# A change to a kernel

A Trainium2 kernel in raw Bass. Each change is traced through the code before it is run; then its result is given, and at the end why.

## The inputs

From the reference program:

~~~python
D_MODEL = 1024
BATCH = 1
SEQ = 128
DEPTH = 2
DEC_BATCH = 1
DEC_SEQ = 512
PAST_LEN = 128
GRID_W = 64
N_EVEN = (DEPTH + 1) // 2
N_ODD = DEPTH // 2
ADA_CHUNKS = 6
EPS = 1e-6
HY_WIDTH = D_MODEL // 2
HY_ORDER = 2
HY_BANDS = 16
HY_EMB = 1 + 2 * HY_BANDS
HY_FFN = 64
S5_WIDTH = D_MODEL // 2
S5_CH = 16
S5_GROUPS = S5_WIDTH // S5_CH
S5_P = 64
ML_WIDTH = D_MODEL
ML_HEADS = 8
ML_DH = ML_WIDTH // ML_HEADS
ML_CHUNK = 128
PK_HEADS = 8
PK_DQ = 256
PK_HALF = PK_DQ // 2
N_KEYS = 128
N_EXPERTS = N_KEYS * N_KEYS
PK_TOPK = 16
PEER_BLOCK = 128
kernel_name = 'hyena_s5_mlstm_peer_diffusion_step'
~~~

The reference program's inputs, by name, type and shape:

~~~text
x_prompt: float32 [1, 128, 1024]
x_sample: float32 [1, 512, 1024]
state_s5_re: float32 [1, 1, 2, 32, 64]
state_s5_im: float32 [1, 1, 2, 32, 64]
state_mlstm_C: float32 [1, 1, 2, 8, 128, 128]
state_mlstm_n: float32 [1, 1, 2, 8, 128]
state_mlstm_m: float32 [1, 1, 2, 8]
c: float32 [1, 1024]
c_ctx: float32 [1024]
norm_g: float32 [2, 2, 1024]
ada_w: float32 [2, 1024, 6144]
ada_b: float32 [2, 6144]
final_g: float32 [1024]
ev_w_in: float32 [1, 1024, 2048]
hy_conv_w: float32 [1, 3, 1536]
hy_conv_b: float32 [1, 1536]
hy_w1: float32 [1, 33, 64]
hy_b1: float32 [1, 64]
hy_w2: float32 [1, 64, 64]
hy_b2: float32 [1, 64]
hy_w3: float32 [1, 64, 2048]
hy_freq: float32 [1, 64]
hy_decay: float32 [1, 2048]
hy_bias: float32 [1, 2, 512]
s5_a_re: float32 [1, 2, 32, 64]
s5_a_im: float32 [1, 2, 32, 64]
s5_b_re: float32 [1, 2, 32, 64, 16]
s5_b_im: float32 [1, 2, 32, 64, 16]
s5_c_re: float32 [1, 2, 32, 16, 64]
s5_c_im: float32 [1, 2, 32, 16, 64]
s5_log_step: float32 [1, 2, 32]
s5_d: float32 [1, 512]
s5_glu_w: float32 [1, 512, 512]
s5_glu_b: float32 [1, 512]
ev_w_out: float32 [1, 1024, 1024]
od_w_in: float32 [1, 1024, 4128]
od_gate_b: float32 [1, 4, 8]
ml_conv_w: float32 [1, 3, 2048]
ml_conv_b: float32 [1, 2048]
ml_norm_g: float32 [1, 1024]
od_w_out: float32 [1, 1024, 1024]
pk_w_q: float32 [2, 1024, 2048]
pk_keys: float32 [2, 8, 2, 128, 128]
pk_u: float32 [2, 16384, 1024]
pk_v: float32 [2, 16384, 1024]
~~~

## The kernel

This version passes the check below. Parts that the changes do not touch are left out, as marked.

~~~python
import math
from contextlib import ExitStack, contextmanager
import numpy as np
import concourse.bass as bass
from concourse import mybir
F32 = mybir.dt.float32
U32 = mybir.dt.uint32
I32 = mybir.dt.int32
ALU = mybir.AluOpType
ACT = mybir.ActivationFunctionType
AX = mybir.AxisListType
P = 128
D = 1024
# ... lines 14 to 20 left out
HALF = 512
# ... lines 22 to 30 left out
class Line:
# ... lines 32 to 36 left out
    def count(self, ins):
        self.n += 1
        ins.then_inc(self.sem, 1)
        return self.n
# ... lines 41 to 46 left out
    def loop(self, start, stop, per):
        before, was = self.n, self.at
        assert isinstance(was, int)
        with self.eng.Fori(start, stop) as i:
            self.at, self.n = was + before + (i - start) * per, 0
            yield i
            assert self.n == per, (self.n, per)
        self.at, self.n = was + before + (stop - start) * per, 0
# ... lines 55 to 71 left out
def buf(ctx, nc, name, shape, dt=F32):
    return ctx.enter_context(nc.sbuf_tensor(numbered(name), shape, dt))
# ... lines 74 to 80 left out
def norm_modulate(nc, ps, X, H, HT, ident, mod, gain, layer, shift, scale):
    with stage(nc, "rows_in", "squared", "rooted", "dve_line", "h_ready", "turned",
               "copied") as (ctx, (rows_in, squared, rooted, dve_line, h_ready, turned, copied)):
# ... lines 84 to 97 left out
        def _(act):
# ... lines 99 to 102 left out
            act.wait_ge(dve_line, 2)
# ... lines 104 to 111 left out
        def _(dve):
            line = Line(dve, dve_line)
# ... lines 114 to 131 left out
                t, q = n // 2, n % 2
                if q == 0:
                    pe.wait_ge(h_ready, t + 1)
                if n >= 4:
                    pe.wait_ge(copied, n - 3)
                for k in range(4):
                    mm = pe.transpose(ps[:, (n % 4) * HALF + k * P:(n % 4) * HALF + (k + 1) * P],
                                      H[:, t, (4 * q + k) * P:(4 * q + k + 1) * P], ident[:])
                mm.then_inc(turned, 1)
HEADS = 8
TOPK = 16
SLOTS = HEADS * TOPK
CODES = 2 * HEADS
LOWEST = -3.0e38
DENSE_TILES = (2, 3, 4)
ROW_TILES = (0, 1)
ORDER = DENSE_TILES + ROW_TILES
ND, NR = len(DENSE_TILES), len(ROW_TILES)
DENSE = ND * P
KEYS_A_GROUP = 8
GROUPS_OF_KEYS = P // KEYS_A_GROUP
# ... lines 153 to 173 stand in the diff
def chunk_of_row(n):
    return next(c for c in range(P) if rows_by(c) > n)
def experts(nc, T, ps, X, mod, gates, ident, layer):
    names = [f"row_in{b}" for b in range(RING)]
# ... lines 178 to 189 stand in the diff
        row_in, block_in = rings[:RING], rings[RING:]
        gates_put, gates_got = (gates_put0, gates_put1), (gates_got0, gates_got1)
        H = buf(ctx, nc, "h_rows", [P, NR, D])
        HT = buf(ctx, nc, "h_dense_T", [P, KD, DENSE])
        blk = buf(ctx, nc, "blocks", [P, BLOCKS, D])
        shared = buf(ctx, nc, "shared", [P, 3 * 2 * D])
        cand = buf(ctx, nc, "sums", [P, HEADS, 2 * P])
        rest = buf(ctx, nc, "rest", [P, 4, 2 * P])
        top = buf(ctx, nc, "top_value", [P, NT, CODES, TOPK])
# ... lines 199 to 205 stand in the diff
        iota128 = buf(ctx, nc, "iota128", [P, P])
        e = buf(ctx, nc, "exp_score", [P, HEADS, TOPK])
        e_sum = buf(ctx, nc, "exp_sum", [P, HEADS])
        idx = buf(ctx, nc, "expert", [P, NR, SLOTS], U32)
        dots = buf(ctx, nc, "own_dots", [P, NR, SLOTS])
        act_w = buf(ctx, nc, "expert_weight", [P, NR, SLOTS])
# ... lines 212 to 221 stand in the diff
                     for h in (shared[:, 4 * D:5 * D], acc[:, 0, :])]
        second_hot = [h.rearrange("p (b n) -> p b n", n=P)
                      for h in (shared[:, 5 * D:6 * D], acc[:, 1, :])]
        staged = [shared[:, b * 2 * D:(b + 1) * 2 * D].rearrange("p (g t j) -> p g t j", t=BATCH,
                                                                j=KEYS_A_GROUP) for b in range(2)]
        gate_in = [shared[:, b * 3 * D:(b + 1) * 3 * D] for b in range(2)]
        gate_of = [g.rearrange("p (t j) -> p t j", j=KEYS_A_GROUP) for g in gate_in]
        g_row = cand[:, :, :].rearrange("p (g h) n -> p g (h n)", g=2)
        gain, scale, shift, junk = rows[:, 0, :], rows[:, 1:3, :], rows[:, 3:5, :], rows[:, 5, :]
        qc = [dense_act[:, 2 * c:2 * c + 2, :].rearrange("p b n -> p (b n)") for c in range(2)]
        at_f = rest[:, 0, :].rearrange("p (a s) -> p a s", a=2)
        pick = cand[:, :, :].rearrange("p h (k j) -> p h k j", j=TOPK)
        table_u, table_v = T[f"pk_u{layer}"], T[f"pk_v{layer}"]
        U, V, W = T[f"pk_u_turned{layer}"], table_v, T[f"pk_w_q{layer}"]
        batches = DENSE // BATCH
        def h_of(i):
            return rows[:, 6 + i, :] if i < ND else H[:, i - ND, :]
        def scores(c):
            return ps[:, (4 + 2 * (c % 2)) * HALF:(4 + 2 * (c % 2)) * HALF + NT * P].rearrange(
                "p (t n) -> p t n", t=NT)
        def hot(hots, n, count=1):
            at_ = n % (HOTS // 2)
# ... lines 244 to 250 stand in the diff
            for g in range(2):
                for dst, c in ((scale, 4), (shift, 3)):
                    sp.dma_start(dst[:, g, :], mod_row(mod, layer, g, c)).then_inc(rows_in, 16)
            def load(n, src):
                b = n % BLOCKS
                if n >= BLOCKS:
                    sp.wait_ge(block_used, n - BLOCKS + 1)
                sp.dma_start(blk[:, b, :], src).then_inc(block_in[b], 16)
            for c in range(CODES):
                load(c, W[c])
                if c == 1:
                    sp.dma_start(keys, T["pk_keys"][layer]).then_inc(keys_in, 16)
# ... lines 263 to 269 stand in the diff
                        sp.dma_start(gate_in[b], gates[b].rearrange("i t j -> i (t j)")
                                     ).then_inc(gates_got[b], 16)
                elif c % KEYS_A_GROUP == BLOCKS // 2 and c + KEYS_A_GROUP < P:
                    g = c // KEYS_A_GROUP + 1
                    sp.wait_ge(weighed, KEYS_A_GROUP * (g - 1))
                    sp.dma_start(gate_in[g % 2], gates[g].rearrange("i t j -> i (t j)")
                                 ).then_inc(gates_got[g % 2], 16)
                if c == 5 * KEYS_A_GROUP:
                    sp.wait_ge(g_free, 1)
                    for g in range(2):
                        sp.dma_start(g_row[:, g, :], mod_row(mod, layer, g, 5)).then_inc(g_in, 16)
                load(block_of_sums(c), V[c * P:(c + 1) * P, :])
                if c + AHEAD < P:
                    load(block_of_dots(c + AHEAD), U[c + AHEAD])
        @block.gpsimd
        def _(pool):
            pool.iota(iota16[:], pattern=[[1, TOPK]], base=0, channel_multiplier=0,
                      allow_small_or_imprecise_dtypes=True).then_inc(iota_done, 1)
            pool.iota(iota128[:], pattern=[[1, P]], base=0, channel_multiplier=0,
                      allow_small_or_imprecise_dtypes=True).then_inc(iota_done, 1)
            pool.wait_ge(iota_done, 2)
            for z in range(ND):
# ... lines 292 to 298 stand in the diff
                    pool.tensor_scalar(hot(first_hot, n), iota128[:],
                                       cols[:, z, 0, t:t + 1], None, ALU.is_equal
                                       ).then_inc(hot_first, 1)
            for x in range(NR):
                pool.wait_ge(idx_ready, x + 1)
                for n in range(2 * SLOTS):
                    table, r = (table_u, table_v)[n // SLOTS], 2 * SLOTS * x + n
                    if r % FREED == 0 and r + FREED > RING:
                        pool.wait_ge(row_used, r + FREED - RING)
                    pool.indirect_dma_start(
                        out=rows[:, r % RING, :], out_offset=None, in_=table,
                        in_offset=bass.IndirectOffsetOnAxis(
                            ap=idx[:, x, n % SLOTS:n % SLOTS + 1], axis=0),
                    ).then_inc(row_in[r % RING], 16)
        @block.scalar
        def _(act):
            def turned_out(n):
                i, half_ = n // 2, n % 2
                act.wait_ge(turned, n + 1)
                at_ = (6 + n % 2) * HALF
                out, t = (HT, i) if i < ND else (HTR, i - ND)
                act.activation(out[:, 4 * half_:4 * half_ + 4, t * P:(t + 1) * P],
                               ps[:, at_:at_ + HALF].rearrange("p (k c) -> p k c", k=4),
                               ACT.Copy).then_inc(ht_out, 1)
            def queries(c):
                act.wait_ge(block_used, c + 1)
                if c >= 2:
                    act.wait_ge(scored, c - 1)
                at_ = 2 * (c % 2) * HALF
                act.activation(qc[c % 2][:, 0:DENSE], ps[:, at_:at_ + DENSE], ACT.Copy)
                act.activation(qc[c % 2][:, DENSE:TOK], ps[:, at_ + HALF:at_ + HALF + NR * P],
                               ACT.Copy).then_inc(q_out, 1)
            def exponentials(i):
                act.wait_ge(exp_in, i + 1)
                act.activation(e[:], e[:], ACT.Exp).then_inc(exp_out, 1)
            def gelu(c):
                act.wait_ge(block_used, block_of_dots(c) + 1)
                if c >= AHEAD:
                    act.wait_ge(weighed, c - AHEAD + 1)
                act.activation(dense_act[:, c % AHEAD, :], dense_dots(c), ACT.Gelu_apprx_tanh
                               ).then_inc(dots_out, 1)
            def columns(z):
                act.wait_ge(cols_turned, z + 1)
                at_ = (4 + z % 2) * HALF
                act.activation(cols[:, z].rearrange("p a t -> p (a t)"), ps[:, at_:at_ + 3 * P],
                               ACT.Copy).then_inc(cols_out, 1)
            def first_hots(g):
# ... lines 346 to 348 left out
                act.wait_ge(cols_out, z + 1)
                for j in range(4):
                    ins = act.activation(hot(first_hot, 4 * g + j), iota128[:], ACT.Abs,
                                         bias=cols[:, z, 0, t + j:t + j + 1], scale=-1.0)
                ins.then_inc(distances, 1)
                act.wait_ge(distances, before(g) + 1)
                four = hot(first_hot, 4 * g, 4)
                act.activation(four, four, ACT.Relu, bias=iota128[:, 1:2], scale=-1.0
                               ).then_inc(hot_by_act, 1)
            def spread_tile(z):
                for g in range(z * P // 4, (z + 1) * P // 4):
                    if g + 2 < DENSE // 4 and by_act(g + 2):
# ... lines 361 to 363 left out
                        act.wait_ge(gates_put[k % 2], 16 * (k // 2))
                    act.wait_ge(spread, 4 * (g + 1))
                    at_ = (g % 4) * HALF
                    act.activation(staged[k % 2][:, :, 4 * part:4 * part + 4, :],
                                   ps[:, at_:at_ + HALF].rearrange("p (t g j) -> p g t j", t=4,
                                                                   j=KEYS_A_GROUP),
                                   ACT.Copy).then_inc(spread_out, 1)
                    if part == BATCH // 4 - 1:
                        act.wait_ge(spread_out, g + 1)
                        act.dma_start(gates[:, :, k * BATCH:(k + 1) * BATCH, :].rearrange(
                            "g i t j -> i g (t j)"), staged[k % 2].rearrange(
                                "p g t j -> p g (t j)")).then_inc(gates_put[k % 2], 16)
            for i, t in enumerate(ORDER):
                act.activation(junk, X[:, t, :], ACT.Square,
                               accum_out=ms[:, i:i + 1]).then_inc(squared, 1)
                act.wait_ge(squared, i + 1)
            act.wait_ge(ms_ready, 1)
            act.activation(root[:], ms[:], ACT.Sqrt).then_inc(rooted, 1)
            for n in range(2 * NT):
                turned_out(n)
            for c in range(CODES):
# ... lines 385 to 391 stand in the diff
            for g in range(2):
                if by_act(g):
# ... lines 394 to 404 stand in the diff
                        act.wait_ge(own_dots, x + 1)
                        act.activation(act_w[:, x, :], dots[:, x, :], ACT.Gelu_apprx_tanh
                                       ).then_inc(own_gelu, 1)
        @block.tensor
        def _(pe):
            def turn(n):
                i, half_ = n // 2, n % 2
                pe.wait_ge(h_ready, i + 1)
                if n >= 2:
                    pe.wait_ge(ht_out, n - 1)
                for k in range(4):
                    at_ = (6 + n % 2) * HALF + k * P
                    mm = pe.transpose(ps[:, at_:at_ + P],
                                      h_of(i)[:, (4 * half_ + k) * P:(4 * half_ + k + 1) * P],
                                      ident[:])
                mm.then_inc(turned, 1)
            def next_block(n):
                pe.wait_ge(block_in[n % BLOCKS], 16 * (n // BLOCKS + 1))
                return blk[:, n % BLOCKS, :]
            def queries(c):
                w = next_block(c)
                if c >= 2:
                    pe.wait_ge(q_out, c - 1)
                at_ = 2 * (c % 2) * HALF
                for k in range(KD):
                    lhs = w[:, k * P:(k + 1) * P]
                    pe.matmul(ps[:, at_:at_ + DENSE], lhs, HT[:, k, :],
# ... lines 432 to 435 left out
            def score(c):
                pe.wait_ge(q_out, c + 1)
                if c >= 2:
                    pe.wait_ge(score_used, c - 1)
                for i in range(NT):
                    mm = pe.matmul(scores(c)[:, i, :], qc[c % 2][:, i * P:(i + 1) * P],
                                   keys[:, c, :], start=True, stop=True)
                mm.then_inc(scored, 1)
            def chunk_dots(c):
                u = next_block(block_of_dots(c))
                if c >= 2:
                    pe.wait_ge(dots_out, c - 1)
                for k in range(KD):
                    mm = pe.matmul(dense_dots(c), u[:, k * P:(k + 1) * P], HT[:, k, :],
                                   start=(k == 0), stop=(k == KD - 1))
                mm.then_inc(block_used, 1)
            def columns(z):
                pe.wait_ge(cols_set, z + 1)
                if z >= 2:
                    pe.wait_ge(cols_out, z - 1)
                for a in range(3):
                    at_ = (4 + z % 2) * HALF + a * P
                    mm = pe.transpose(ps[:, at_:at_ + P], picked[:, z, a, :], ident[:])
                mm.then_inc(cols_turned, 1)
            def spread_tile(z):
                for g in range(z * P // 4, (z + 1) * P // 4):
                    if g >= 4:
# ... lines 463 to 468 stand in the diff
                    for j in range(4):
                        n, at_ = 4 * g + j, (g % 4) * HALF + j * P
                        pe.matmul(ps[:, at_:at_ + P], hot(second_hot, n), hot(first_hot, n),
                                  start=True, stop=True).then_inc(spread, 1)
            def chunk_sums(c):
                v = next_block(block_of_sums(c))
                pe.wait_ge(weighed, c + 1)
                for z in range(ND):
                    for half_ in range(2):
                        at_ = (2 * z + half_) * HALF
                        mm = pe.matmul(ps[:, at_:at_ + HALF], wt[:, c % WEIGHED, z * P:(z + 1) * P],
                                       v[:, half_ * HALF:(half_ + 1) * HALF],
                                       start=(c == 0), stop=(c == P - 1))
                mm.then_inc(block_used, 1)
            for n in range(2 * NT):
                turn(n)
            pe.wait_ge(ht_out, 2 * NT)
            pe.wait_ge(keys_in, 16)
            for c in range(CODES):
                queries(c)
# ... lines 489 to 502 stand in the diff
                if c + AHEAD < P:
                    chunk_dots(c + AHEAD)
        @block.vector
        def _(dve):
            line = Line(dve, dve_line)
            dve.wait_ge(squared, NT)
            line.then(dve.tensor_scalar(ms[:], ms[:], 1.0 / D, EPS, ALU.mult, ALU.add))
            dve.reciprocal(ms[:], ms[:]).then_inc(ms_ready, 1)
            dve.wait_ge(rows_in, 80)
            for g in range(2):
                line.count(dve.scalar_tensor_tensor(out=scale[:, g, :], in0=scale[:, g, :],
                                                    scalar=1.0, in1=gain, op0=ALU.add,
                                                    op1=ALU.mult))
            line.settle()
            dve.wait_ge(rooted, 1)
            for i, t in enumerate(ORDER):
                g = group_of(t)
                line.then(dve.scalar_tensor_tensor(out=h_of(i), in0=X[:, t, :],
                                                   scalar=root[:, i:i + 1], in1=scale[:, g, :],
                                                   op0=ALU.mult, op1=ALU.mult))
                dve.tensor_tensor(h_of(i), h_of(i), shift[:, g, :], ALU.add).then_inc(h_ready, 1)
            dve.wait_ge(h_ready, NT)
            dve.wait_ge(iota_done, 2)
# ... lines 526 to 534 left out
            def by_code(c):
                dve.wait_ge(scored, c + 1)
# ... lines 537 to 542 left out
                dve.sem_inc(score_used, 1)
# ... lines 544 to 546 left out
            def by_head_dense(h):
                for z in range(ND):
                    line.count(dve.tensor_tensor(
                        pick[:, z], pairs(z)[:, h, 0, :].unsqueeze(2).to_broadcast(wide[:1] + wide[2:]),
                        pairs(z)[:, h, 1, :].unsqueeze(1).to_broadcast(wide[:1] + wide[2:]), ALU.add))
                for step in range(4):
                    line.settle()
                    for z in range(ND):
# ... lines 555 to 557 left out
            def by_head(i):
# ... lines 559 to 561 left out
                line.count(dve.tensor_tensor(pick, pair[:, :, 0, :].unsqueeze(3).to_broadcast(wide),
                                             pair[:, :, 1, :].unsqueeze(2).to_broadcast(wide),
                                             ALU.add))
                yield
                for part in range(2):
                    for step in range(4):
                        line.settle()
                        for r in range(4):
                            h = 4 * part + r
                            line.count(search(step, cand[:, h, :], rest[:, r, :], best[:, h, :],
                                              at[:, h, :]))
                            yield
                yield from experts_of(i, best, at)
            def experts_of(i, best, at):
                pair = pairs(i)
                line.settle()
                dve.tensor_tensor(e[:], best, best[:, :, 0:1].to_broadcast([P, HEADS, TOPK]),
                                  ALU.subtract).then_inc(exp_in, 1)
                yield
                flat = at.rearrange("p h k -> p (h k)")
                dve.tensor_scalar(at_part[:, 0, :], flat, 4, None, ALU.logical_shift_right)
                line.count(dve.tensor_scalar(at_part[:, 1, :], flat, TOPK - 1, None,
                                             ALU.bitwise_and))
# ... lines 585 to 591 stand in the diff
                for a in range(2):
                    line.settle()
                    line.count(dve.tensor_tensor(
                        one_of, iota16[:, :].unsqueeze(1).to_broadcast(many),
                        at_f[:, a, :].unsqueeze(2).to_broadcast(many), ALU.is_equal))
                    yield
                    line.settle()
                    line.count(dve.tensor_tensor(
                        pick, pick, pair[:, :, a, :].unsqueeze(2).to_broadcast(wide), ALU.mult))
                    yield
                    line.settle()
                    line.count(dve.tensor_reduce(picked[:, i, a, :], one_of, AX.X, ALU.add))
                    yield
                line.settle()
                if i == NT - 1:
                    dve.sem_inc(g_free, 1)
                if i >= ND:
                    dve.scalar_tensor_tensor(
                        out=idx[:, i - ND, :], in0=picked[:, i, 0, :], scalar=float(P),
                        in1=picked[:, i, 1, :], op0=ALU.mult, op1=ALU.add).then_inc(idx_ready, 1)
                    yield
                dve.wait_ge(exp_out, i + 1)
                line.then(dve.tensor_reduce(e_sum[:], e[:], AX.X, ALU.add))
                yield
                line.then(dve.reciprocal(e_sum[:], e_sum[:]))
                yield
                line.then(dve.tensor_tensor(
                    picked[:, i, 2, :].rearrange("p (h k) -> p h k", h=HEADS), e[:],
                    e_sum[:, :].unsqueeze(2).to_broadcast([P, HEADS, TOPK]), ALU.mult))
                if i < ND:
                    dve.sem_inc(cols_set, 1)
                yield
            def second_hots(z):
                dve.wait_ge(cols_out, z + 1)
                for t in range(P):
# ... lines 627 to 632 stand in the diff
            def weigh(c):
                g = c // KEYS_A_GROUP
                if c % KEYS_A_GROUP == 0:
                    dve.wait_ge(gates_got[g % 2], 16 * (g // 2 + 1))
                dve.wait_ge(dots_out, c + 1)
                if c >= WEIGHED:
                    dve.wait_ge(block_used, block_of_sums(c - WEIGHED) + 1)
                dve.tensor_tensor(wt[:, c % WEIGHED, :], dense_act[:, c % AHEAD, :],
                                  gate_of[g % 2][:, :, c % KEYS_A_GROUP], ALU.mult
                                  ).then_inc(weighed, 1)
            def add_to_x(t, value):
                line.then(dve.tensor_tensor(acc[:, 0, :], value, g_row[:, group_of(t), :],
                                            ALU.mult))
                line.then(dve.tensor_tensor(X[:, t, :], X[:, t, :], acc[:, 0, :], ALU.add))
            def own_rows(x):
                first = 2 * SLOTS * x
                for n in range(SLOTS):
                    r = first + n
                    dve.wait_ge(row_in[r % RING], 16 * (r // RING + 1))
                    dve.tensor_tensor_reduce(rows[:, r % RING, :], rows[:, r % RING, :], H[:, x, :],
                                             1.0, 0.0, ALU.mult, ALU.add, dots[:, x, n:n + 1]
                                             ).then_inc(row_used, 1)
                    if n < SLOTS - 1:
                        yield
                dve.wait_ge(row_used, first + SLOTS)
# ... lines 658 to 660 left out
                line.then(dve.tensor_tensor(act_w[:, x, :], act_w[:, x, :], picked[:, ND + x, 2, :],
                                            ALU.mult))
                for n in range(SLOTS):
                    r = first + SLOTS + n
                    dve.wait_ge(row_in[r % RING], 16 * (r // RING + 1))
                    a, by = acc[:, n % 2, :], act_w[:, x, n:n + 1]
                    if n < 2:
                        ins = dve.tensor_scalar(a, rows[:, r % RING, :], by, None, ALU.mult)
                    else:
                        dve.wait_ge(row_used, r - 1)
                        ins = dve.scalar_tensor_tensor(out=a, in0=rows[:, r % RING, :], scalar=by,
                                                       in1=a, op0=ALU.mult, op1=ALU.add)
                    ins.then_inc(row_used, 1)
                    if n < SLOTS - 1:
                        yield
                dve.wait_ge(row_used, first + 2 * SLOTS)
                line.then(dve.tensor_tensor(acc[:, 0, :], acc[:, 0, :], acc[:, 1, :], ALU.add))
                dve.wait_ge(g_in, 32)
                add_to_x(ROW_TILES[x], acc[:, 0, :])
                yield
            for c in range(CODES):
                by_code(c)
                if c % 2 == 1:
                    by_head_dense(c // 2)
            for z in range(ND):
                for _ in experts_of(z, best_of[:, z], at_of[:, z]):
                    pass
            for z in range(ND):
# ... lines 689 to 697 stand in the diff
            for z, t in enumerate(DENSE_TILES):
                if z == 0:
                    dve.wait_ge(block_used, block_of_sums(P - 1) + 1)
                add_to_x(t, ps[:, 2 * z * HALF:2 * (z + 1) * HALF])
HYW = 512
HYF = 64
EMB = 33
DFT = P + (LAT // P) * LAT
def dft_block(m, src, dst):
    if dst == 0:
        return m[:, 0:P]
    at = P + (src - 1) * LAT + (dst - 1) * P
    return m[:, at:at + P]
def sources(tile):
    return (0,) if tile == 0 else tuple(range(1, NT))
def start(nc, T, ps, X, ident, cond_s, mod, KC, KS, spare):
    blocks = MOD_FIRST // HALF
    with stage(nc, "cond_in", "small_in", "decay_in", "ada_in0", "ada_in1", "x_in", "bias_in",
               "dft_in", "ident_set", "cond_ready", "ada_used", "rows_added", "mod_out", "x_ready",
               "layer_done", "args_ready", "sines_done", "taps_raw", "env_done", "taps_done",
               "ab_ready", "sq_done", "sums_done", "rooted", "sqrt_done", "dft_done", "dft_out",
               "dve_line", "act_line") as (
            ctx, (cond_in, small_in, decay_in, ada_in0, ada_in1, x_in, bias_in, dft_in, ident_set,
                  cond_ready, ada_used, rows_added, mod_out, x_ready, layer_done, args_ready,
                  sines_done, taps_raw, env_done, taps_done, ab_ready, sq_done, sums_done, rooted,
                  sqrt_done, dft_done, dft_out, dve_line, act_line)):
# ... lines 724 to 737 left out
        AB = buf(ctx, nc, "taps", [P, 2, NT, 2, HYW])
# ... lines 739 to 743 left out
        A, B = AB[:, 0], AB[:, 1]
# ... lines 745 to 856 left out
        def _(dve):
            line = Line(dve, dve_line)
# ... lines 859 to 871 left out
            for t in range(NT):
# ... lines 873 to 876 left out
                dve.tensor_tensor(A[:, t], raw[:, :, 0, :], e[:, :, 0, :], ALU.mult)
# ... lines 878 to 881 left out
                dve.tensor_tensor(B[:, t], A[:, t], tmp[:], ALU.subtract)
                line.then(dve.tensor_tensor(A[:, t], A[:, t], tmp[:], ALU.add))
# ... lines 884 to 891 left out
            for t in range(NT):
                if t:
                    dve.wait_ge(sums_done, t)
                a, b = (v[:, t].rearrange("p o c -> p (o c)") for v in (A, B))
# ... lines 896 to 915 left out
    line.then(dve.scalar_tensor_tensor(out=arg[:], in0=turn[:], scalar=-hi, in1=arg[:],
                                       op0=ALU.mult, op1=ALU.add))
    line.then(dve.scalar_tensor_tensor(out=arg[:], in0=turn[:], scalar=-(TWO_PI - hi),
                                       in1=arg[:], op0=ALU.mult, op1=ALU.add))
# ... lines 920 to 929 left out
def even_inputs(nc, T, ps, HT, VG, US, ident, mats, bias, mats_in, s, spare):
    hyena, blocks = 3 * HYW // P, 16
    with stage(nc, "w_in0", "w_in1", "used", "x_out", "x_used", "taps_in", "conv_done", "turned",
               "vg_out", "dve_line", "par_in", "phi_set", "sines_done") as (
            ctx, (w_in0, w_in1, used, x_out, x_used, taps_in, conv_done, turned, vg_out,
                  dve_line, par_in, phi_set, sines_done)):
# ... lines 936 to 1029 left out
        def _(dve):
            line = Line(dve, dve_line)
            dve.wait_ge(taps_in, 16)
            dve.sem_inc(turned, 2)
            with line.loop(0, hyena // 2, 8) as i:
                for b in range(2):
                    line.then(dve.tensor_copy(cur[:, :].unsqueeze(1),
# ... lines 1037 to 1043 left out
def hyena_convolve(nc, ps, VG, KC, KS, MIXT, ident, mats, bias, mats_in):
    with stage(nc, "angles", "mixed", "lines", "z_ready", "turned", "out_done",
               "dve_line") as (
            ctx, (angles, mixed, lines, z_ready, turned, out_done, dve_line)):
        cf, sf, ci, si = mats
        R = buf(ctx, nc, "product_re", [P, NT, HYW])
        I = buf(ctx, nc, "product_im", [P, NT, HYW])
# ... lines 1051 to 1100 left out
        def _(dve):
            line = Line(dve, dve_line)
# ... lines 1103 to 1128 left out
CHUNKS = TOK // T4
CTX_CHUNKS = CTX // T4
# ... lines 1131 to 1154 left out
        def buf(ctx, nc, name, shape):
            return ctx.enter_context(nc.sbuf_tensor(numbered(name), shape, F32, side="right"))
# ... lines 1157 to 1167 left out
def s5_parameters(line, dve, s, phi, par_in, phi_set, sines_done):
# ... lines 1169 to 1171 left out
    whole, pw, tmp = phi[9:12]
# ... lines 1173 to 1191 left out
    one(tt(s.kept[:], par[:, 3:5, :], s.r4[:, :].unsqueeze(1).to_broadcast([P, 2, n]), ALU.mult))
# ... lines 1193 to 1208 left out
        for to, d, k, back in ((s.pb, 0, T4, True), (s.pb, 1, T4, False),
                               (s.pc, 0, T4 + 1, False), (s.pc, 1, T4 + 1, True)):
# ... lines 1211 to 1228 left out
    fr_w, fi_w = (f[:, :].unsqueeze(2).to_broadcast(wide) for f in (fr, fi))
# ... lines 1230 to 1235 left out
def s5(nc, T, ps, US, G, MIXT, ident, s, out_re, out_im, cond_s, mod):
    with stage(nc, "steps_in", "dve_line", "act_line", "pool_line", "cleared", "u_by_act",
# ... lines 1238 to 1241 left out
            ctx, (steps_in, dve_line, act_line, pool_line, cleared, u_by_act, u_by_dve, b_set,
# ... lines 1243 to 1264 left out
        A = buf(ctx, nc, "s5_decay", [P, 8, CHUNKS])
# ... lines 1266 to 1317 left out
        def _(pool):
# ... lines 1319 to 1322 left out
            pool.memset(A[:], 0.0).then_inc(cleared, 1)
# ... lines 1324 to 1326 left out
            def angles(m):
                s = steps[:, :].unsqueeze(1).to_broadcast(wide)
                both, hi, lo = (hl[:, c, quad(m)].unsqueeze(2).to_broadcast(wide)
# ... lines 1330 to 1341 left out
            def decays(m):
                if m:
                    pool.wait_ge(scan_done, 2 * m)
                for a, z in PARTS:
                    ins = pool.tensor_copy(A[:, :, a + 1:z],
                                           r4[:, quad(m)].unsqueeze(2).to_broadcast(
# ... lines 1348 to 1540 left out
        def _(dve):
            line = Line(dve, dve_line)
# ... lines 1543 to 1546 left out
            def inputs(m):
# ... lines 1548 to 1550 left out
                p_re, p_im = (pb[:, part, quad(m), :].unsqueeze(3).to_broadcast(size)
                              for part in range(2))
                b_re, b_im = (B[:, part, quad(m), :].unsqueeze(2).to_broadcast(size)
# ... lines 1554 to 1566 left out
            def readouts(m):
# ... lines 1568 to 1571 left out
                re, im = (pc[:, part, quad(m), :].unsqueeze(3).to_broadcast(size)
                          for part in range(2))
                c_re, c_im, c_neg = (c[:, quad(m), :].unsqueeze(2).to_broadcast(size)
# ... lines 1575 to 1602 left out
            def turn_in(m):
# ... lines 1604 to 1617 left out
                for part, w in ((0, W[0]), (1, W[2])):
                    line.count(tt(w[:, :, at:at + 1], w[:, :, at:at + 1],
                                  kept[:, part, quad(m)].unsqueeze(2), ALU.add))
                line.settle()
            def scans(m):
# ... lines 1623 to 1626 left out
                for to, src in ((W[1], W[0]), (W[3], W[2])):
                    dve.tensor_tensor_scan(
                        to[:, :, :].rearrange("p n c -> p (n c)"),
                        A[:, :, :].rearrange("p n c -> p (n c)"),
# ... lines 1631 to 1644 left out
                last = CTX_CHUNKS - 1
                for part, (x, y, op) in enumerate(((W[0], W[1], ALU.subtract),
                                                   (W[2], W[3], ALU.add))):
                    for n, (a, z) in enumerate(PARTS):
                        for d in range(2):
# ... lines 1650 to 1657 left out
                            else:
                                line.count(dve.tensor_copy(
                                    begin, par[:, 3 + part, quad(m)][:, k].unsqueeze(2)))
                    ends = [w[:, :, last:last + 1].rearrange("p (d k) c -> p d (k c)", d=2)
# ... lines 1662 to 1671 left out
            dve.tensor_tensor(diag[:], ident[0:2 * S5C, 0:2 * S5C].unsqueeze(1).to_broadcast(
                [2 * S5C, PAIRS, 2 * S5C]),
                s.d32[:, :].unsqueeze(2).to_broadcast([2 * S5C, PAIRS, 2 * S5C]), ALU.mult
# ... lines 1675 to 1726 left out
def project_out(nc, ps, MIXT, w, w_in, X, mod, layer, g_chunk):
    with stage(nc, "g_in", "mm_done", "bank_free", "dve_line") as (
            ctx, (g_in, mm_done, bank_free, dve_line)):
# ... lines 1730 to 1749 left out
        def _(dve):
            dve.wait_ge(g_in, 32)
            for n in range(2 * NT):
# ... lines 1753 to 1759 left out
                dve.tensor_tensor(X[:, t, col], X[:, t, col], tmp[:, c, :], ALU.add
                                  ).then_inc(dve_line, 1)
            dve.wait_ge(dve_line, 2 * NT)
MLH = 8
VN = P + 1
KINDS = 4
def mlstm_inputs(nc, T, ps, HT, ident, QK, VX, O, negM, COLS, KEEP, out_m):
# ... lines 1767 to 1770 left out
    with stage(nc, "in_done", "mm_done", "raw_ready", "abs_done", "e_ready", "ln_done", "x_ready",
               "exp_done", "rows_ready", "dve_line", "turned", "m_out", "w_in0", "w_in1", "used",
               "qk_out", "taps_in", "conv_done", "silu_done", "tok_done", "tok_out") as (
            ctx, (in_done, mm_done, raw_ready, abs_done, e_ready, ln_done, x_ready, exp_done,
                  rows_ready, dve_line, turned, m_out, w_in0, w_in1, used, qk_out, taps_in,
# ... lines 1776 to 1808 left out
        def _(sp):
# ... lines 1810 to 1827 left out
            sp.dma_start(out_m[0].unsqueeze(1), mn[:, 0, 0:1],
                         allow_slow_non_contiguous=True).then_inc(m_out, 16)
            sp.dma_start(out_m[1].unsqueeze(1), mn[:, 1, NT - 1:NT],
# ... lines 1831 to 1881 left out
        def _(act):
# ... lines 1883 to 1889 left out
            def drain(i, c):
                act.wait_ge(used, 2 * i + (c + 1))
                for z in range(2):
                    ins = act.activation(QK[:, bass.ds(2 * i + c, 1), z * EVEN:(z + 1) * EVEN],
                                         ps[:, QKB[c][z]:QKB[c][z] + EVEN].unsqueeze(1), ACT.Copy)
                ins.then_inc(qk_out, 1)
            def silu(n, c):
                act.wait_ge(conv_done, n + 1)
                act.activation(QK[:, bass.ds(n, 1), :], y[:, c, :].unsqueeze(1),
# ... lines 1899 to 1925 left out
        def _(dve):
            line = Line(dve, dve_line)
# ... lines 1928 to 1954 left out
            last = lambda a, c: chunks(a)[:, c, P - 1:P]
# ... lines 1956 to 1958 left out
            for step in range(NT):
                both = [((0, None), (1, 2), (2, 3), (3, 4), (4, None))[step],
                        ((4, None), (0, 1), (1, 2), (2, 3), (3, None))[step]]
                for d, (c, after) in enumerate(both):
                    ins = tt(ML[:, d, c:c + 1], mp[:, d, c:c + 1], last(M, d * NT + c), ALU.max)
                one(ins)
                for d, (c, after) in enumerate(both):
                    ins = tt(mn[:, d, c:c + 1], ML[:, d, c:c + 1], last(b[:, :], d * NT + c),
# ... lines 1967 to 1972 left out
            mpw = flat(mp[:, :, :]).unsqueeze(2).to_broadcast(wide)
            mlw = flat(ML[:, :, :]).unsqueeze(2).to_broadcast(wide)
# ... lines 1975 to 1990 left out
            one(tt(diag[:], ident[0:MLH, 0:MLH].unsqueeze(1).to_broadcast(w8),
                   kp[:, :].unsqueeze(2).to_broadcast(w8), ALU.mult))
# ... lines 1993 to 1995 left out
            with line.loop(0, blocks // 2, 8) as i:
                for c in range(2):
                    dve.wait_ge(qk_out, i * 2 + (c + 1))
                    dve.tensor_copy(src[:, :].unsqueeze(1), QK[:, bass.ds(i * 2 + c, 1), :])
                    line.then(dve.tensor_copy(cur[:, :].unsqueeze(1),
# ... lines 2001 to 2031 left out
def mlstm_cells(nc, T, ps, QK, KT, VX, HM, negM, COLS, KEEP, ident, out_C, out_n):
    with stage(nc, "cn_in", "v_ones", "mask_line", "mask_done", "pair_set", "pair_copied",
               "scores_done", "exp_done", "kw_set", "added_done", "share_done", "share_out",
               "st_done", "chunk_done", "state_set", "tail_done", "dve_line", "state_out") as (
            ctx, (cn_in, v_ones, mask_line, mask_done, pair_set, pair_copied, scores_done,
                  exp_done, kw_set, added_done, share_done, share_out, st_done, chunk_done,
                  state_set, tail_done,
                  dve_line, state_out)):
# ... lines 2040 to 2049 left out
        cols = buf(ctx, nc, "cols_heads", [P, KINDS * 2 * NT, 2])
# ... lines 2051 to 2060 left out
        def units(bank):
            return (ps[:, bank * HALF:(bank + 2) * HALF].rearrange("p (d n) -> p d n", d=2)
# ... lines 2063 to 2066 left out
        def col(kind, i):
            a, z = (kind * 2 * NT + d * NT + t for d, t in enumerate(tiles(i)))
            return cols[:, a:z + 1:z - a, :]
        @block.sync
        def _(sp):
            sp.dma_start(CN0[:], T["ml_CN0"]).then_inc(cn_in, 16)
            sp.wait_ge(state_set, (pairs - 1) * (NT + 1) + 2)
            for d in range(2):
                sp.dma_start(out_C[d].rearrange("h k v -> k h v"), CNo[:, d, :, 0:P]
                             ).then_inc(state_out, 16)
                sp.dma_start(out_n[d].rearrange("h k -> k h").unsqueeze(2), CNo[:, d, :, P:VN],
# ... lines 2078 to 2113 left out
        def _(pe):
            pe.wait_ge(mask_done, 2)
            pe.wait_ge(v_ones, 1)
            def scores(i):
                for d, t in enumerate(tiles(i)):
                    tile = slice(t * P, (t + 1) * P)
                    pe.matmul(es[:, d, :, 0, :], ident[:],
                              mask[:, d, :].unsqueeze(1).to_broadcast([P, 2, P]),
# ... lines 2122 to 2156 left out
        def _(dve):
            line = Line(dve, dve_line)
# ... lines 2159 to 2164 left out
            def weigh_keys(p, i):
                for d, t in enumerate(tiles(i)):
                    ins = tt(kw[:, d], KT[:, t, bass.ds(p * 2, 2), :],
                             col(1, i)[:, d, :].unsqueeze(2).to_broadcast([P, 2, P]), ALU.mult)
                ins.then_inc(kw_set, 1)
            with line.loop(0, pairs, 7 * NT + 2) as p:
                dve.tensor_copy(own[:], ident[0:MLH, bass.ds(p * 2, 2)])
                dve.tensor_copy(cols[:], COLS[:, :, bass.ds(p * 2, 2)])
# ... lines 2173 to 2180 left out
                for i in range(NT):
                    a, z = i, NT + (NT - 1 - tiles(i)[1])
                    kept = keep[:, a:z + 1:z - a, :].unsqueeze(3).to_broadcast(full)
# ... lines 2184 to 2204 left out
                    one(tt(den[:], den[:], col(3, i).unsqueeze(3), ALU.max))
                    one(dve.reciprocal(den[:], den[:]))
                    for d, t in enumerate(tiles(i)):
                        out = HM[:, t, bass.ds(p * 2, 2), :]
                        row = nd[:, d, :, 0:P]
                        by = den[:, d].to_broadcast([P, 2, P])
# ... lines 2211 to 2217 left out
def mlstm_finish(nc, T, ps, HM, O, MIXT, ident, w_out, w_out_in):
    with stage(nc, "g_in", "silu_done", "ms_ready", "rooted", "dve_line", "h_ready", "turned",
               "out_done") as (ctx, (g_in, silu_done, ms_ready, rooted, dve_line, h_ready, turned,
# ... lines 2221 to 2242 left out
        def _(dve):
            line = Line(dve, dve_line)
# ... lines 2245 to 2253 left out
            for t in range(NT):
                flat = HM[:, t].rearrange("p h v -> p (h v)")
                one(tt(HM[:, t], HM[:, t], ms[:, t, :].unsqueeze(2).to_broadcast([P, MLH, P]),
# ... lines 2257 to 2270 left out
def finish(nc, T, X, out):
    with stage(nc, "g_in", "squared", "ms_ready", "rooted", "y_ready", "dve_line", "y_out") as (
            ctx, (g_in, squared, ms_ready, rooted, y_ready, dve_line, y_out)):
# ... lines 2274 to 2293 left out
        def _(dve):
            line = Line(dve, dve_line)
# ... lines 2296 to 2303 left out
def trunk(nc, T, O):
    mod = nc.dram_tensor("mod_rows_dram", [2, MOD], F32, kind="Internal").ap()
    gates = nc.dram_tensor("gates_dram", [GROUPS_OF_KEYS, P, DENSE, KEYS_A_GROUP], F32,
                           kind="Internal").ap()
    with ExitStack() as ctx:
        ps = ctx.enter_context(nc.psum_tensor("banks", [P, 8 * HALF], F32))
# ... lines 2310 to 2371 left out
def host_arrays(inp):
# ... lines 2373 to 2443 left out
    a["pk_keys"] = inp["pk_keys"].transpose(0, 4, 1, 2, 3).reshape(2, P, CODES, P)
# ... lines 2445 to 2460 left out
~~~

## The check

Each version is built for the chip and then run in the instruction-level simulator with its race detector on. The run must end, and the outputs must be finite and agree with the reference within bounds. A version can fail by a data race, a semaphore race, a deadlock, NaN or inf, wrong values, a read of memory that it has not written, or a refusal by the build. The simulator fills memory that was never written with NaN and refuses most reads of bytes that still belong to an earlier tile.

## Change 1, to the kernel above

~~~diff
--- before.py
+++ after.py
@@ -153,21 +153,26 @@
 RING = 10
 FREED = 2
 BLOCKS = 6
-AHEAD = 16
+AHEAD = 20
 WEIGHED = 3
 HOTS = 16
 BATCH = 16
-EARLY = 12
-SIDE = 3
-FIRST_ROWS = 16
+EARLY = (0, 9, 13, 16)
+BEFORE = 33
+FIRST_ROWS = 3
+HOT_MAKERS = "PAPDPAPADPAPPDAP"
+def maker(g):
+    return HOT_MAKERS[g % len(HOT_MAKERS)]
 def by_act(g):
-    return g % 8 in (1, 4, 6)
+    return maker(g) == "A"
 def before(g):
-    return sum(by_act(k) == by_act(g) for k in range(g))
+    return sum(maker(k) == maker(g) for k in range(g))
 def block_of_dots(c):
     return CODES + c if c < AHEAD else CODES + AHEAD + 2 * (c - AHEAD) + 1
 def block_of_sums(c):
     return CODES + AHEAD + (2 * c if c <= P - AHEAD else P - AHEAD + c)
+def side_steps(c):
+    return 8 if c < FIRST_ROWS else 3
 def rows_by(c):
     n = max(0, c + 1 - FIRST_ROWS)
     return min(2 * SLOTS * NR, 4 * n + 2 * n // 3)
@@ -178,12 +183,12 @@
     blocks = [f"block_in{b}" for b in range(BLOCKS)]
     with stage(nc, "rows_in", "squared", "ms_ready", "rooted", "h_ready", "turned", "ht_out",
                "keys_in", "block_used", "q_out", "scored", "score_used", "exp_in", "exp_out",
-               "dve_line", "iota_done", "distances", "hot_by_act", "cols_set", "cols_turned", "cols_out", "hot_first",
+               "dve_line", "iota_done", "distances", "hot_by_act", "hot_by_dve", "cols_set", "cols_turned", "cols_out", "hot_first",
                "hot_second", "spread", "spread_out", "gates_put0", "gates_put1", "gates_got0",
                "gates_got1", "dots_out", "weighed", "idx_ready", "row_used", "own_dots", "own_gelu",
                "g_free", "g_in", *names, *blocks) as (
             ctx, (rows_in, squared, ms_ready, rooted, h_ready, turned, ht_out, keys_in, block_used,
-                  q_out, scored, score_used, exp_in, exp_out, dve_line, iota_done, distances, hot_by_act, cols_set,
+                  q_out, scored, score_used, exp_in, exp_out, dve_line, iota_done, distances, hot_by_act, hot_by_dve, cols_set,
                   cols_turned, cols_out, hot_first, hot_second, spread, spread_out, gates_put0,
                   gates_put1, gates_got0, gates_got1, dots_out, weighed, idx_ready, row_used,
                   own_dots, own_gelu, g_free, g_in, *rings)):
@@ -199,7 +204,6 @@
         where = buf(ctx, nc, "top_index", [P, NT, CODES, TOPK], U32)
         best_of = buf(ctx, nc, "best_value", [P, ND, HEADS, TOPK])
         at_of = buf(ctx, nc, "best_at", [P, ND, HEADS, TOPK], U32)
-        at_part = buf(ctx, nc, "best_part", [P, 2, SLOTS], U32)
         picked = buf(ctx, nc, "picked", [P, NT, 3, SLOTS])
         cols = buf(ctx, nc, "picked_T", [P, ND, 3, P])
         iota16 = buf(ctx, nc, "iota16", [P, TOPK])
@@ -212,10 +216,12 @@
         rows = buf(ctx, nc, "expert_rows", [P, RING, D])
         acc = buf(ctx, nc, "acc", [P, 2, D])
         dense_act = buf(ctx, nc, "dense_act", [P, AHEAD, DENSE])
-        wt = buf(ctx, nc, "dense_weight", [P, WEIGHED, DENSE])
         ms = buf(ctx, nc, "mean_square", [P, NT])
         root = buf(ctx, nc, "root", [P, NT])
         block = ctx.enter_context(nc.Block())
+        wt = cols[:, :, :, :].rearrange("p z a t -> p (z a t)").rearrange(
+            "p (b t) -> p b t", t=DENSE)
+        at_part = act_w[:, :, :].bitcast(U32)
         keys = shared[:, 0:2 * D].rearrange("p (c n) -> p c n", c=CODES)
         HTR = shared[:, 2 * D:4 * D].rearrange("p (k t) -> p k t", k=KD)
         first_hot = [h.rearrange("p (b n) -> p b n", n=P)
@@ -244,7 +250,8 @@
             two = hots[n // (HOTS // 2) % 2]
             return two[:, at_, :] if count == 1 else two[:, at_:at_ + count, :]
         def dense_dots(c):
-            return ps[:, (6 + c % 2) * HALF:(6 + c % 2) * HALF + DENSE]
+            bank = c % 2 if c < EARLY[ND] else 6 + c % 2
+            return ps[:, bank * HALF:bank * HALF + DENSE]
         @block.sync
         def _(sp):
             sp.dma_start(gain, T["norm_g"][layer, 1].partition_broadcast(P)).then_inc(rows_in, 16)
@@ -263,7 +270,7 @@
             for c in range(AHEAD):
                 load(block_of_dots(c), U[c])
             for c in range(P):
-                if c == BLOCKS // 2:
+                if c == 1:
                     for b in range(2):
                         sp.wait_ge(gates_put[b], 16 * batches // 2)
                     for b in range(2):
@@ -292,7 +299,7 @@
                 pool.wait_ge(cols_out, z + 1)
                 for t in range(P):
                     n = z * P + t
-                    if by_act(n // 4):
+                    if maker(n // 4) != "P":
                         continue
                     if n % 4 == 0 and n >= HOTS:
                         pool.wait_ge(spread, n + 4 - HOTS)
@@ -385,7 +392,7 @@
                 queries(c)
             for z in range(ND):
                 exponentials(z)
-                for c in range(z * EARLY // ND, (z + 1) * EARLY // ND):
+                for c in range(EARLY[z], EARLY[z + 1]):
                     gelu(c)
                 columns(z)
             act.wait_ge(iota_done, 2)
@@ -394,11 +401,11 @@
                     first_hots(g)
             for z in range(ND):
                 spread_tile(z)
-            for c in range(EARLY, AHEAD):
+            for c in range(EARLY[ND], AHEAD):
                 gelu(c)
             for c in range(P - AHEAD):
-                if c in (11, 25):
-                    exponentials(3 if c == 11 else 4)
+                if c in (0, 12):
+                    exponentials(ND + c // 12)
                 gelu(c + AHEAD)
                 for x in range(NR):
                     if c == chunk_of_row(2 * SLOTS * x + SLOTS - 1):
@@ -463,6 +470,8 @@
                         pe.wait_ge(spread_out, g - 3)
                     if by_act(g):
                         pe.wait_ge(hot_by_act, before(g) + 1)
+                    elif maker(g) == "D":
+                        pe.wait_ge(hot_by_dve, before(g) + 1)
                     else:
                         pe.wait_ge(hot_first, 4 * (before(g) + 1))
                     pe.wait_ge(hot_second, 4 * g + 4)
@@ -489,14 +498,16 @@
                 if c:
                     score(c - 1)
             score(CODES - 1)
-            pe.wait_ge(score_used, CODES)
             for z in range(ND):
-                for c in range(z * EARLY // ND, (z + 1) * EARLY // ND):
+                for c in range(EARLY[z], EARLY[z + 1]):
                     chunk_dots(c)
+                if z == 0:
+                    pe.wait_ge(score_used, CODES)
                 columns(z)
+            pe.wait_ge(dots_out, EARLY[ND])
             for z in range(ND):
                 spread_tile(z)
-            for c in range(EARLY, AHEAD):
+            for c in range(EARLY[ND], AHEAD):
                 chunk_dots(c)
             for c in range(P):
                 chunk_sums(c)
@@ -585,7 +596,7 @@
                 yield
                 dve.tensor_copy(top[:, i], where[:, i])
                 line.settle()
-                line.count(dve.tensor_copy(at_f, at_part[:]))
+                line.count(dve.tensor_copy(at_f, at_part))
                 yield
                 many = [P, SLOTS, TOPK]
                 one_of = pick.rearrange("p h k j -> p (h k) j")
@@ -627,6 +638,11 @@
                     n = z * P + t
                     if n % 4 == 0 and n >= HOTS:
                         dve.wait_ge(spread, n + 4 - HOTS)
+                    if n % 4 == 0 and maker(n // 4) == "D":
+                        dve.tensor_tensor(hot(first_hot, n, 4),
+                                          iota128[:, :].unsqueeze(1).to_broadcast([P, 4, P]),
+                                          cols[:, z, 0, t:t + 4].unsqueeze(2).to_broadcast(
+                                              [P, 4, P]), ALU.is_equal).then_inc(hot_by_dve, 1)
                     dve.tensor_scalar(hot(second_hot, n), iota128[:],
                                       cols[:, z, 1, t:t + 1], cols[:, z, 2, t:t + 1],
                                       ALU.is_equal, ALU.mult).then_inc(hot_second, 1)
@@ -689,9 +705,11 @@
                 second_hots(z)
             last = (x for i in range(ND, NT) for x in by_head(i))
             taken = (x for n in range(NR) for x in own_rows(n))
+            for _ in range(BEFORE):
+                next(last)
             for c in range(P):
                 weigh(c)
-                for _ in range(SIDE):
+                for _ in range(side_steps(c)):
                     next(last, None)
                 for _ in range(rows_by(c) - (rows_by(c - 1) if c else 0)):
                     next(taken, None)
~~~

### Trace

1. Diff, in order.
 - Constants: AHEAD 16 to 20, `EARLY = (0, 9, 13, 16)`, BEFORE, FIRST_ROWS 3, `maker`, `side_steps`.
 - New semaphore `hot_by_dve`.
 - `at_part` becomes a bitcast of `act_w`; `wt` becomes a view of `cols`.
 - `dense_dots` uses banks 0/1 for c < 16, then 6/7.
 - SP's gate load moves from c == 3 to c == 1.
 - Pool skips groups not its own; DVE makes the "D" groups in one four-wide op.
 - ScalarE and PE follow the new EARLY; exponentials move to c = 0 and 12.
 - PE's `score_used` wait moves after the first dots; a `dots_out` wait is added before the spread.
 - DVE takes 33 steps of `last` before the chunk loop, then 8 or 3 per chunk.

2. Space. `dense_act` grows 4*384*4 = 6144 B; `wt` frees 3*384*4 = 4608 B and `at_part` frees 1024 B. Growth is 512 B per partition, so no sum is needed.

3. Block numbers. Dots 0..19 are blocks 16..35. `block_of_sums(0)` = 36, `block_of_dots(20)` = 37, `block_of_dots(127)` = 36+214+1 = 251, `block_of_sums(108)` = 252, `block_of_sums(109)` = 36+108+109 = 253. This matches SP's load order and PE's `chunk_sums` then `chunk_dots` order.

4. Does SP's wait on `gates_put` at c == 1 lock? Before it SP issues blocks 36 and 37, needing `block_used` 31 and 32. PE raises 16 by queries and 16 by early dots 0..15 before the spread, so 32 is reached. The spread needs no later block. `batches` = 24, so each `gates_put` reaches 192 as waited. No cycle.

5. What does the moved branch do to its `elif`? It remains `elif c % KEYS_A_GROUP == BLOCKS // 2 and c + KEYS_A_GROUP < P`, with BLOCKS // 2 = 3.
 - Before: c = 3 took the `if`, so the `elif` first ran at c = 11 with g = 2.
 - After, c = 1: the `if` loads gates[0] into gate_in[0] and gates[1] into gate_in[1], each adding 16 to its `gates_got`.
 - After, c = 3: 3 % 8 == 3 and 11 < 128, so the `elif` runs with g = 3 // 8 + 1 = 1. It executes `sp.wait_ge(weighed, 0)`, which holds nothing, then loads gates[1] into gate_in[1] a second time and adds another 16 to gates_got[1].
 - c = 11: g = 2, wait 8, gate_in[0]. c = 19: g = 3, wait 16, gate_in[1], bringing gates_got[1] to 48 where the reader counts on 32.

6. Is the second write of gate_in[1] ordered after the first? SP's waits between c = 1 and c = 3 are the `block_used` waits in `load` for blocks 38 to 41 (33 to 36). Those values come from PE's chunk dots 16..19, which do not wait on gates_got. The Trainium skill's DMA page says that DMAs through one engine or queue are not ordered in their writes and that only the full completion semaphore orders them. Two DMA writes to the same 12 KiB of each partition are thus unordered.

7. Does the reader's wait on `gates_got[1]` cover the second write? `weigh(8)` waits `gates_got[1], 16`. One DMA's full count is 16, while two are outstanding or done, so the second load's write is not covered by this wait. DVE reads `gate_of[1][:, :, 0]` behind this wait.
 Later, `weigh(24)` (g = 3) waits 16*(3//2+1) = 32, already supplied by the duplicate. The load of gates[3], issued at c = 19 after `weighed` 16, is then not covered by this wait. The shift persists for every odd group: the wait is always one load behind.

8. `wt` over `cols`: [3,3,128] is 1152 elements, equal to 3*384. weigh(0) first waits gates_got[0], whose DMA follows both `gates_put` totals, hence all `spread_out`, all `spread`, and so every hot maker's read of `cols`. Closed by `sp.wait_ge(gates_put[b], 16 * batches // 2)`.

9. `at_part` over `act_w`: [P,2,128] in both. `by_head` has 33 yields before `experts_of`, and about 16 after, so two tiles take near 100 steps. 33 run early, 24 in chunks 0..2, the rest by about chunk 17. `act_w` is first written after 128 own rows: n = 28 gives 112+18 = 130, so chunk 30, after DVE's `own_dots`. No overlap.

10. Banks 0/1 for early dots: queries used them, and score(15) waits `q_out` 16, so ScalarE has read them. The spread into banks 0..3 follows `pe.wait_ge(dots_out, EARLY[ND])`. Banks 4..7 still hold scores until `score_used`, CODES, which PE waits before `columns(0)`, hence before chunk 16 in bank 6. Ordered.

11. Hot makers: a "D" group writes four slots in one op after the slot wait `spread >= n + 4 - HOTS` and after `cols_out`. PE waits `hot_by_dve` at before(g)+1, and one increment per group matches. Pool adds four per "P" group, matching 4*(before+1). All operands are in SBUF.

12. Exponentials: ScalarE at c = 0 waits `exp_in` 4, which DVE gives at its 34th step, just after weigh(0); weigh(0) needs only dots_out 1, already given. At c = 12, `exp_in` 5 comes around DVE's chunk 11. No cycle.

13. Weighing. The only fault found is the duplicate load in step 5, present on every schedule because c = 3 always takes the `elif`. It first appears as the second DMA write to gate_in[1] unordered with the first. The same increments also leave the count of `gates_got[1]` one load ahead of its waits from group 3, but those waits come later than the overlapping writes. The forecast is a data race on gate_in[1], with a semaphore race as the next most likely report.

Verdict before the run: it fails with a data race (chance of passing: 4 in 100).

### Result

The version failed with a data race.

~~~text
RaceCondition: Single-core race (core 0)
WRITE(shared_0) without proper synchronization with prior op WRITE(shared_0) that updates gates_got1_0 to 16, but this WRITE only waited on gates_got1_0 >= 0 since its last clear or decrement (256 increments before that are not counted). Both are SDMA packets (numbered per (queue, engine) ring, over the whole run, in the order their producers registered them): prior is packets on HWDGE queue of SP (qSPDynamicHW) engines 0,1,2,3,4,5,6,7,8,9,10,11,12,13,14,15 (#160 on engine 0); current is packets on HWDGE queue of SP (qSPDynamicHW) engines 0,1,2,3,4,5,6,7,8,9,10,11,12,13,14,15 (#165 on engine 0 [cut]
Prior Instruction I-4031 :  SP DMACopy out=[dt.float32@shared_0_set+3072:[[6144, 128], [1, 3072]]] in=[dt.float32@gates_dram_set+393216:[[3072, 128], [1, 3072]]] queue=qSPDynamicHW mode=Copy oob_is_err=True cce_op=AluOpType.bypass single_packet=False ant_dge_precooked=True  update:S[gates_got1_0]+=16
Current Instruction I-4041 :  SP DMACopy wait:S[weighed_0]>=0 out=[dt.float32@shared_0_set+3072:[[6144, 128], [1, 3072]]] in=[dt.float32@gates_dram_set+393216:[[3072, 128], [1, 3072]]] queue=qSPDynamicHW mode=Copy oob_is_err=True cce_op=AluOpType.bypass single_packet=False ant_dge_precooked=True  update:S[gates_got1_0]+=16
~~~

## Trying a fix

Steps 5 and 6 found this. I-4031 is the load of gates[1] at c == 1, I-4041 the repeat at c == 3, whose `weighed_0` >= 0 holds nothing. The `elif` must skip c == 3, which also restores the counts on `gates_got1`.

~~~diff
--- before.py
+++ after.py
@@ -277,5 +277,5 @@
                         sp.dma_start(gate_in[b], gates[b].rearrange("i t j -> i (t j)")
                                      ).then_inc(gates_got[b], 16)
-                elif c % KEYS_A_GROUP == BLOCKS // 2 and c + KEYS_A_GROUP < P:
+                elif c % KEYS_A_GROUP == BLOCKS // 2 and BLOCKS // 2 < c < P - KEYS_A_GROUP:
                     g = c // KEYS_A_GROUP + 1
                     sp.wait_ge(weighed, KEYS_A_GROUP * (g - 1))
~~~

The `elif` now runs at c = 11, 19, ..., 115 for groups 2 to 15, so each group is loaded once, each parity receives eight loads, and every reload waits for `weighed` of the group it replaces. The early load at c == 1 stays. No space or wait is added. The remaining risk is a fault hidden behind the first, in the views over `cols` and `act_w` or in the new order of exponentials; the printed waits appear to order them. Chance of passing: 86 in 100.

The patched version passed the check.

The patched version passed: each group of gates is loaded once, and the accesses of `gate_in` are ordered in the simulator; it was not run on a chip. The patch cures the fault. It gives up nothing of the change, since the early load at `c == 1`, the longer `AHEAD` and the new hot makers all stay, and it adds no wait. The forecast's worry about the views over `cols` and `act_w` did not come true on this run.

## Why change 1 failed

The deciding rule is from the Trainium skill's DMA page: a later DMA is not ordered after an earlier one's write by sharing its engine or queue; a wait for the earlier one's full completion count orders it. Before the change, `if c == BLOCKS // 2:` took c = 3 itself, so the `elif` stayed idle until c = 11. The two conditions shared one number, and the change moved only one of them.

On a chip, both writes carry the same bytes, but the extra 16 remains. `weigh(24)` waits for 32, which the two gates[1] loads already supply, so that wait does not cover gates[3].

The trace in hindsight. Step 5 decided it, and steps 6 and 7 gave the ordering and the shifted count. The message confirms the double load and its missing wait.

Step 9 is false in "about 16 after": the printed `experts_of` yields 13 times for a row tile, so two tiles take 92 yields and "by about chunk 17" should be chunk 14. Step 12's "around DVE's chunk 11" is one late: the 80th step raises `exp_in` to 5, in chunk 10. Step 12 is false in "weigh(0) needs only dots_out 1": `weigh(0)` also waits for `gates_got[0]` to reach 16, as step 8 says. That load follows `gates_put` DMAs which ScalarE issues before its exponentials at c = 0, so there is still no cycle. Step 2's "so no sum is needed" does not follow from a growth of 512 B; that the version was built and ran shows that the space sufficed. None of these conclusions changes.

The shifted count of steps 7 and 13 was not seen in a run; the patched version removes its cause. Steps 4 and 8 to 12 found no fault, and the pass of the patched version agrees in the simulator.

To carry over. When the constant in an `if` over a loop index changes, run the `elif` at the old index: the old branch may have been what excluded it. Count a duplicated DMA's semaphore increments through the later waits too.
